# A change to a kernel

A Trainium2 kernel in raw Bass for eight cores. Each change is traced through the code before it is run; then its result is given, and at the end why.

## The inputs

From the reference program:

~~~python
D_MODEL = 1024
BATCH = 8
SEQ = 4096
DEPTH = 1
D_ATTN = D_MODEL // 2
D_LRU = D_MODEL - D_ATTN
DIFF_HEAD_DIM = 64
N_DIFF_HEADS = D_ATTN // (2 * DIFF_HEAD_DIM)
DIFF_V_DIM = 2 * DIFF_HEAD_DIM
Q_BLOCK = 128
NUM_BUCKETS = 32
MAX_DISTANCE = 128
LRU_BLOCKS = 8
LRU_BLOCK_DIM = D_LRU // LRU_BLOCKS
CONV_WIDTH = 4
LRU_C = 8.0
D_FF = int(math.ceil(D_MODEL * 8 / 3 / 256) * 256)
D_IN = 3 * D_ATTN + 2 * D_LRU
NORM_EPS = 1e-6
def setup_inputs(seed: int = 0) -> dict:
    key = jax.random.key(seed)
    ks = jax.random.split(key, 24)
    f32 = jnp.float32
    def nrm(k, shape, scale):
        return jax.random.normal(k, shape, f32) * scale
    def gain(k, shape):
        return 1.0 + 0.05 * jax.random.normal(k, shape, f32)
    u = jax.random.uniform(ks[13], (DEPTH, 2, D_LRU), f32, 0.9, 0.999)
    a0 = u ** (1.0 / LRU_C)
    lru_lambda = jnp.log(a0) - jnp.log1p(-a0)
    return {
        "x": jax.random.normal(ks[0], (BATCH, SEQ, D_MODEL), f32),
        "attn_norm_g": gain(ks[1], (DEPTH, D_MODEL)),
        "w_in": nrm(ks[2], (DEPTH, D_MODEL, D_IN), D_MODEL ** -0.5),
        "lambda_q1": nrm(ks[3], (DEPTH, DIFF_HEAD_DIM), 0.1),
        "lambda_k1": nrm(ks[4], (DEPTH, DIFF_HEAD_DIM), 0.1),
        "lambda_q2": nrm(ks[5], (DEPTH, DIFF_HEAD_DIM), 0.1),
        "lambda_k2": nrm(ks[6], (DEPTH, DIFF_HEAD_DIM), 0.1),
        "subln_g": gain(ks[7], (DEPTH, DIFF_V_DIM)),
        "rel_bias": nrm(ks[8], (NUM_BUCKETS, N_DIFF_HEADS), 0.5),
        "conv_w": nrm(ks[9], (DEPTH, CONV_WIDTH, D_LRU), CONV_WIDTH ** -0.5),
        "conv_b": nrm(ks[10], (DEPTH, D_LRU), 0.01),
        "w_rg": nrm(ks[11], (DEPTH, 2, LRU_BLOCKS, LRU_BLOCK_DIM, LRU_BLOCK_DIM), LRU_BLOCK_DIM ** -0.5),
        "b_rg": nrm(ks[12], (DEPTH, 2, D_LRU), 0.01),
        "w_ig": nrm(ks[14], (DEPTH, 2, LRU_BLOCKS, LRU_BLOCK_DIM, LRU_BLOCK_DIM), LRU_BLOCK_DIM ** -0.5),
        "b_ig": nrm(ks[15], (DEPTH, 2, D_LRU), 0.01),
        "lru_lambda": lru_lambda,
        "w_out": nrm(ks[16], (DEPTH, D_MODEL, D_MODEL), D_MODEL ** -0.5),
        "ffn_norm_g": gain(ks[17], (DEPTH, D_MODEL)),
        "w_gate": nrm(ks[18], (DEPTH, D_MODEL, D_FF), D_MODEL ** -0.5),
        "w_up": nrm(ks[19], (DEPTH, D_MODEL, D_FF), D_MODEL ** -0.5),
        "w_down": nrm(ks[20], (DEPTH, D_FF, D_MODEL), D_FF ** -0.5),
        "final_norm_g": gain(ks[21], (D_MODEL,)),
    }
~~~

## The kernel

This version passes the check below. Parts that the changes do not touch are left out, as marked.

~~~python
import math
import contextlib
import numpy as np
import ml_dtypes
import concourse.bass as bass
import concourse.mybir as mybir
from concourse.bass_utils import run_bass_kernel_spmd
F32 = mybir.dt.float32
BF16 = mybir.dt.bfloat16
ALU = mybir.AluOpType
AF = mybir.ActivationFunctionType
AXX = mybir.AxisListType.X
P = 128
T = 4096
D = 1024
NT = T // P
TB = 512
NB = T // TB
DC = D // P
D_IN = 2560
D_FF = 2816
FC = D_FF // P
NH = 4
EPS = 1e-6
LAMBDA_INIT = 0.8 - 0.6 * math.exp(-0.3 * 0)
GV_LEN = 1280
STRIP_W = 1153
PC_G1, PC_G2, PC_CW, PC_CB, PC_BR, PC_BI, PC_LL, PC_SG = 0, 8, 16, 32, 36, 44, 52, 60
CC_NLAM, CC_SG, CC_CS, CC_CS2 = 0, 1, 2, 10
UNITS = [(h, qb) for qb in range(NB - 1, -1, -1) for h in range(NH)]
NU = len(UNITS)
NSTEP = NU * NT
NPT = 6
LAG = 3
VW = 130
OCOLS = 3 * 129
OUT = [(w, s) for w in range(2) for s in range(4)]
def is_near(g):
    u, kt = divmod(g, NT)
    delta = kt * P - UNITS[u][1] * TB
    return -218 < delta < 602
NEAR_BEFORE = [0]
for _g in range(NSTEP):
    NEAR_BEFORE.append(NEAR_BEFORE[-1] + (1 if is_near(_g) else 0))
def close_at(u):
    qb = UNITS[u + 1][1]
    return 1 if qb >= 2 else (7 if qb == 0 else 11)
class Chain:
    def __init__(self, sem):
        self.sem = sem
        self.n = 0
    def link(self, ins):
        self.n += 1
        ins.then_inc(self.sem, 1)
        return self.n
class Kern:
    pass
def dram_tensors(k, nc):
    def din(name, shape, dt=F32):
        return nc.dram_tensor(name, list(shape), dt, kind="ExternalInput").ap()
    def scratch(name, shape, dt=BF16):
        return nc.dram_tensor(name, list(shape), dt, kind="Internal").ap()
# ... lines 63 to 75 left out
    k.out_d = nc.dram_tensor("out", [T, D], F32, kind="ExternalOutput").ap()
# ... lines 77 to 85 left out
    k.gv_t = nc.dram_tensor("gv_scr", [NH, GV_LEN], F32, kind="Internal")
# ... lines 87 to 91 left out
COLS = {"X": 1536, "V": 1024, "K": 512, "G": 2048, "Q": 0}
def pool_consts(k, pool):
    pool.memset(k.hal[:], 0.0).then_inc(k.s_zero, 1)
    for i in range(2):
        pool.memset(k.XR[i][:, TB + 3:TB + 4], 0.0).then_inc(k.s_zero, 1)
    for what in "XVKG":
        c0 = COLS[what]
        pool.dma_start(out=k.w_in[:, :, c0:c0 + 512], in_=k.w_in_v[:, :, c0:c0 + 512]).then_inc(k.d_win[what], 16)
    pool.dma_start(out=k.wbd[:], in_=k.wbd_d).then_inc(k.d_wbd, 16)
    pool.dma_start(out=k.w_in[:, :, 0:512], in_=k.w_in_v[:, :, 0:512]).then_inc(k.d_win["Q"], 16)
    pool.memset(k.Vt[:, :, :, P:P + 1], 1.0)
def load_x(k, sp, t):
    if t >= XT:
        sp.wait_ge(k.s_nb, t - XT + 1)
    sp.dma_start(out=k.xt[t % XT][:], in_=k.x_d[t * P:(t + 1) * P, :]).then_inc(k.d_xt[t % XT], 16)
def sp_consts(k, sp):
    load_x(k, sp, 0)
    sp.dma_start(out=k.prm[:], in_=k.prm_d).then_inc(k.d_prm, 16)
    sp.dma_start(out=k.ident[:], in_=k.ident_d).then_inc(k.d_prm, 16)
    for t in range(1, 4):
        load_x(k, sp, t)
    sp.dma_start(out=k.lamv, in_=k.lamv_d).then_inc(k.d_lam, 16)
    for t in range(4, 8):
        load_x(k, sp, t)
    sp.wait_ge(k.s_gv, 3)
    sp.dma_start(out=k.gv_t.ap(), in_=k.gv_sb).then_inc(k.d_gv, 16)
def gv_cols(n):
    return min(512, GV_LEN - n * 512)
def gv_bank(k, n):
    return k.pj[3][0:NH, :] if n == 2 else k.pzt[0:NH, n, :]
def pe_consts(k, pe):
    pe.wait_ge(k.d_rel, 32)
    for n in range(3):
        m = pe.matmul(gv_bank(k, n)[:, 0:gv_cols(n)], lhsT=k.relb[:], rhs=k.oh[:, n * 512:n * 512 + gv_cols(n)], start=True, stop=True)
    m.then_inc(k.s_gvm, 1)
# ... lines 127 to 149 left out
DVE_CONSTS = 8
def act_loads(k, act):
    act.dma_start(out=k.relb[:], in_=k.relb_d).then_inc(k.d_rel, 16)
    act.dma_start(out=k.oh, in_=k.oh_d).then_inc(k.d_rel, 16)
def act_consts(k, act):
    act.wait_ge(k.d_prm, 32)
    act.activation(out=k.tmpc[:, 4:12], in_=k.prm[:, PC_LL:PC_LL + 8], func=AF.Exp, scale=-1.0).then_inc(k.s_act0, 1)
    act.wait_ge(k.s_act0, 1)
    act.activation(out=k.tmpc[:, 4:12], in_=k.tmpc[:, 4:12], func=AF.Ln, bias=1.0).then_inc(k.s_act0, 1)
    act.wait_ge(k.s_dve0, 4)
    act.activation(out=k.tmpc[:, 2:4], in_=k.tmpc[:, 0:2], func=AF.Exp).then_inc(k.s_act0, 1)
XT = 4
RING = 3
GROUPS = [(w, c) for w, cs in (("X", (0, 1)), ("V", (0, 1)), ("X", (2, 3)), ("V", (2, 3)), ("K", (0, 1, 2, 3)),
                               ("G", (0, 1, 2, 3)), ("Q", (0, 1, 2, 3))) for c in cs]
NG = len(GROUPS)
def group(i, what, c):
    return NG * i + GROUPS.index((what, c))
def bank(k, what, c):
    return k.pj[GROUPS.index((what, c)) % 4]
def width(i):
    return TB + 1 if i == NB - 1 else TB
def first(i):
    return 1 if i == 0 else 0
def tokens(i):
    return slice(i * TB - 1 + first(i), i * TB - 1 + width(i))
TURN_AFTER = (5, 8, 10, 12)
def wait_kept(k, pe, i, what, c):
    pe.wait_ge({"X": k.s_xev, "V": k.s_vk, "K": k.s_kk, "G": k.s_gk, "Q": k.s_qk}[what], 4 * i + c + 1)
# ... lines 179 to 200 left out
def pool_front(k, pool):
    def gated(m, d):
        W = width(m // 4)
        pool.wait_ge(k.s_ri, 4 * m + 2 * d + 2)
        I = k.I[:, m % 4, d, 0:W]
        pool.tensor_tensor(out=I, in0=I, in1=k.XC[:, m % 4, 0:W], op=ALU.mult).then_inc(k.s_ix, 1)
    for m in range(4 * NB):
        for d in range(2):
            gated(m, d)
        if 2 <= m < 2 + 2 * FRONT_CASTS and m % 2 == 0:
            cast(k, pool, (m - 2) // 2)
def pe_front(k, pe):
    def turn(t):
        pe.wait_ge(k.s_nb, t + 1)
        if t >= 2:
            pe.wait_ge(k.s_nT, t - 1)
        for j in range(DC):
            m = pe.transpose(out=k.ptr[t % 2][:, j, :], in_=k.nb[t % 2][:, j * P:(j + 1) * P], identity=k.ident[:])
        m.then_inc(k.s_tr, 1)
    def project(i, what, c, j0=0, n=DC):
        if j0 == 0:
            wait_group(i, what, c)
# ... lines 223 to 233 left out
    def wait_group(i, what, c):
        g = GROUPS.index((what, c))
        if g >= 4:
            wait_kept(k, pe, i, *GROUPS[g - 4])
        elif i:
            wait_kept(k, pe, i - 1, *GROUPS[NG + g - 4])
        if i == 0 and c == 0:
            pe.wait_ge(k.d_win[what], 16)
        if i == 0 and g == 3:
            pe.wait_ge(k.s_gv, 3)
    def gate(i, r):
# ... lines 245 to 252 left out
        else:
            pe.wait_ge(k.s_ri, max(q - 1, 16 * i))
            pe.matmul(k.pzt[:, 2 * (q % 2), :], lhsT=w, rhs=k.XCb[:, c, 0:TB], start=True, stop=True)
            g = pe.matmul(k.pzt[:, 2 * (q % 2) + 1, 0:1], lhsT=w, rhs=k.XCb[:, c, TB:TB + 1], start=True, stop=True)
# ... lines 257 to 274 left out
def act_front(k, act):
    own = Chain(k.s_st)
    squared = {}
    def square(t):
        act.wait_ge(k.d_xt[t % XT], 16 * (t // XT + 1))
        if t >= 2:
            act.wait_ge(k.s_tr, t - 1 if t < 4 else 4 * (t // 4))
            act.wait_ge(own.sem, squared[t - 2])
        squared[t] = own.link(act.activation(out=k.nb[t % 2][:], in_=k.xt[t % XT][:], func=AF.Square, accum_out=k.stat[:, t:t + 1]))
    def rstd(t, n):
        act.wait_ge(own.sem, own.n)
        own.link(act.activation(out=k.stat[:, NT + t:NT + t + n], in_=k.stat[:, t:t + n], func=AF.Ln, scale=1.0 / D, bias=EPS))
        act.wait_ge(own.sem, own.n)
        act.activation(out=k.stat[:, 2 * NT + t:2 * NT + t + n], in_=k.stat[:, NT + t:NT + t + n], func=AF.Exp,
                       scale=-0.5).then_inc(k.s_rstd, 1)
    def keep_v(i, c):
        act.wait_ge(k.s_pj, group(i, "V", c) + 1)
        act.copy(out=k.Vt[:, 4 * i + c, :, 0:P], in_=bank(k, "V", c)[:].rearrange("p (h d) -> p h d", h=NH)).then_inc(k.s_vk, 1)
    def keep_g(i, c):
        act.wait_ge(k.s_pj, group(i, "G", c) + 1)
        if i:
            act.wait_ge(k.d_st[c], 32 * i)
        act.activation(out=k.st[c][:], in_=bank(k, "G", c)[:], func=AF.Gelu_apprx_tanh).then_inc(k.s_gk, 1)
    def sigmoid(i, r):
        c, d, typ = r // 4, r % 4 // 2, r % 2
# ... lines 300 to 310 left out
    def decay(m):
        b, c = divmod(m, 4)
        W = width(b)
# ... lines 314 to 327 left out
    def root(m):
        U = k.U[:, m % RING, :, 0:width(m // 4)]
        act.wait_ge(k.s_sq, 2 * (m + 1))
        act.activation(out=U, in_=U, func=AF.Ln, scale=-1.0, bias=1.0).then_inc(k.s_ln, 1)
        act.wait_ge(k.s_ln, m + 1)
        act.activation(out=U, in_=U, func=AF.Exp, scale=0.5).then_inc(k.s_le, 1)
# ... lines 334 to 365 left out
def dve_front(k, dve):
    own = Chain(k.s_lru)
    def scale(t):
        dve.wait_ge(k.s_rstd, t + 1 if t < 4 else 4 + t // 4)
        if t >= 2:
            dve.wait_ge(k.s_tr, t - 1)
        dve.tensor_scalar(out=k.nb[t % 2][:], in0=k.xt[t % XT][:], scalar1=k.stat[:, 2 * NT + t:2 * NT + t + 1], scalar2=None,
                          op0=ALU.mult).then_inc(k.s_nb, 1)
    def keep_turned(t):
        i, s = divmod(t, 4)
        dve.wait_ge(k.s_tr, t + 1)
        if i >= 2 and s == 0:
            dve.wait_ge(k.s_pj, NG * (i - 1))
        dve.tensor_tensor(out=k.nT[i % 2][:, :, s * P:(s + 1) * P], in0=k.ptr[t % 2][:],
                          in1=k.prm[:, PC_G1:PC_G1 + DC].unsqueeze(2).to_broadcast([P, DC, P]), op=ALU.mult).then_inc(k.s_nT, 1)
    def keep_x(i, c):
        X = k.XR[c % 2]
        dve.wait_ge(k.s_xc, 4 * i + c - 1) if 4 * i + c >= 2 else dve.wait_ge(k.s_zero, 3)
        if 4 * i + c >= 2:
            dve.wait_ge(own.sem, own.n)
        own.link(dve.tensor_copy(out=X[:, 0:3], in_=k.hal[:, c, :]))
        dve.wait_ge(k.s_pj, group(i, "X", c) + 1)
        dve.tensor_copy(out=X[:, 3:TB + 3], in_=bank(k, "X", c)[:]).then_inc(k.s_xev, 1)
    def conv(i, c):
        m = 4 * i + c
        W = width(i)
        X, XC = k.XR[c % 2], k.XC[:, c, 0:W]
# ... lines 393 to 407 left out
    def cast(i, c):
        m = 4 * i + c
        W = width(i)
        dve.wait_ge(k.s_xc, m + 1)
        if i:
            dve.wait_ge(k.s_g, 4 * (m - 3))
        dve.tensor_copy(out=k.XCb[:, c, 0:W], in_=k.XC[:, c, 0:W]).then_inc(k.s_xcb, 1)
    def scan(m):
        b, c = divmod(m, 4)
        W, cols = width(b), slice(first(b), width(b))
        U = k.U[:, m % RING, :, 0:W]
# ... lines 419 to 424 left out
        H = k.U[:, m % RING, 0, cols]
        dve.tensor_tensor_scan(out=H, data0=k.A[:, m % RING, 0, cols], data1=H, initial=k.carry[:, c:c + 1] if b else 0.0,
                               op0=ALU.mult, op1=ALU.add).then_inc(k.s_scan, 1)
    def carry(m):
        b, c = divmod(m, 4)
        W = width(b)
        dve.wait_ge(k.s_scan, m + 1)
        dve.tensor_copy(out=k.carry[:, c:c + 1], in_=k.U[:, m % RING, 0, W - 1:W]).then_inc(k.s_car, 1)
    def keep_k(i, c):
        dve.wait_ge(k.s_pj, group(i, "K", c) + 1)
        dve.tensor_copy(out=k.kT[:, c, i * TB:(i + 1) * TB], in_=bank(k, "K", c)[:]).then_inc(k.s_kk, 1)
    def keep_q(i, c):
        dve.wait_ge(k.s_pj, group(i, "Q", c) + 1)
        dve.wait_ge(k.d_st[c], 32 * i + 16)
        dve.tensor_scalar(out=k.st[c][:], in0=bank(k, "Q", c)[:], scalar1=0.125, scalar2=None, op0=ALU.mult).then_inc(k.s_qk, 1)
    dve.wait_ge(k.d_prm, 32)
    for t in range(4):
# ... lines 442 to 446 left out
    for i in range(NB + 1):
# ... lines 448 to 487 left out
        for c in range(4):
            if i + 1 < NB:
                keep_turned(t0 + c)
            if i < NB:
                keep_q(i, c)
            if i + 1 < NB and c < 2:
                scale(t0 + c + 2)
CASTS = [("out", r) for r in range(DC)] + [("gate", r) for r in range(DC)] + [("up", r) for r in range(DC)] + \
        [("down", r) for r in range(FC)]
FRONT_CASTS = 13
CAST_STEPS = [26 + 9 * n for n in range(11)] + [128 + 4 * n for n in range(22)]
def cast(k, pool, n):
    what, r = CASTS[n]
    src, dst = {"out": (k.w_out_d, k.w_out_b), "gate": (k.w_gate_d, k.w_gate_b), "up": (k.w_up_d, k.w_up_b),
                "down": (k.w_down_d, k.w_down_b)}[what]
    done = k.d_cast_down[r >= F0[1]] if what == "down" else k.d_cast[what]
    pool.dma_start(out=dst[r * P:(r + 1) * P, :], in_=src[r * P:(r + 1) * P, :]).then_inc(done, 16)
FH = (12, 10)
F0 = (0, 12)
USES = []
# ... lines 508 to 514 left out
NUSE = len(USES)
LOADS = [("out", eh, n2) for n2 in range(2) for eh in range(2)]
# ... lines 517 to 519 left out
    LOADS += [("down", _h, _n2, _t) for _n2 in range(2) for _t in range(3)]
NLOAD = len(LOADS)
WR = 6
HR = 5
FILL = 1.08
MM, TP = 0.216, 0.058
def use(i, *what):
    return NUSE * i + USES.index(what)
def load(i, *what):
    return NLOAD * i + LOADS.index(what)
def close_step(u):
    base = NT * (u + 1)
    if u == NU - 1:
        return base + 3
    return base + (close_at(u) if u < NH else max(close_at(u), 3))
def norm_step(u):
    return close_step(u) + (6 if u < NH else 4)
def turn_step(u):
    return close_step(u) + (10 if u < NH else 5)
def turned_step(u):
    return turn_step(u) + 1
def start_step(i):
    s = turned_step(NH * (i + 1) - 1) + 1
    return s + s % 2
FFN_FROM = start_step(0)
def slot(k, g):
    return k.ps_f if g < FFN_FROM and g % 2 else k.ps_s
def block(i):
    return NB - 1 - i
def scan_step(k, u):
    s = NT * u + (24 if UNITS[u][1] < 4 else 12)
    i = u // NH
    return max(s, k.at[use(i - 2, "U", FC - 1)] + 1) if i >= 2 else s
def resume(program, g, due):
    while due is not None and due <= g:
        due = next(program, None)
    return due
def sp_weave(k, sp):
    def load_q(u):
        h, qb = UNITS[u]
        if u >= 2:
            sp.wait_ge(k.s_s, NT * (u - 1))
        sp.dma_start(out=k.q2[u % 2][:], in_=k.q_s[:, h, qb * TB:(qb + 1) * TB]).then_inc(k.d_q[u % 2], 16)
    def load_strip(h):
        src = bass.AP(tensor=k.gv_t, offset=h * GV_LEN, ap=[[1, P], [1, STRIP_W]])
        sp.dma_start(out=k.strip32[:, h, :], in_=src).then_inc(k.d_strip[h], 16)
    def load_lru(u):
        i, c = divmod(u, 4)
        blk = slice(block(i) * TB, (block(i) + 1) * TB)
        if u:
            sp.wait_ge(k.s_y, u)
        for dst, src in ((k.A2, k.a_s), (k.U2, k.u_s), (k.H2, k.h_s), (k.G2, k.g_s)):
            sp.dma_start(out=dst[:], in_=src[:, c, blk]).then_inc(k.d_lru, 16)
    def weights():
        for i in range(NB):
            for what in LOADS:
                n = load(i, *what)
                yield k.at[k.last[n - WR]] if n >= WR else (60 + 10 * n if n < 4 else 130)
                if i == 0 and what in (("out", 0, 0), ("gate", 0), ("up", 0)):
                    sp.wait_ge(k.d_cast[what[0]], 16 * DC)
                if i == 0 and what[0] == "down" and what[2:] == (0, 0):
                    sp.wait_ge(k.d_cast_down[what[1]], 16 * FH[what[1]])
                if n >= WR:
                    sp.wait_ge(k.s_ffn, k.last[n - WR] + 1)
                if what[0] == "out":
                    _, eh, n2 = what
                    src = k.w_out_v[:, 4 * eh:4 * eh + 4, n2 * 512:(n2 + 1) * 512]
                    dst = k.wr[n % WR][:].rearrange("p (e n) -> p e n", e=4)
                elif what[0] == "down":
                    _, h, n2, t = what
                    f0, f1 = F0[h] + 4 * t, min(F0[h] + 4 * t + 4, F0[h] + FH[h])
                    src = k.w_down_v[:, f0:f1, n2 * 512:(n2 + 1) * 512]
                    dst = k.wr[n % WR][:].rearrange("p (e n) -> p e n", e=4)[:, 0:f1 - f0, :]
                else:
                    src = (k.w_gate_v if what[0] == "gate" else k.w_up_v)[:, :, what[1] * 256:(what[1] + 1) * 256]
                    dst = k.wr[n % WR][:].rearrange("p (j n) -> p j n", j=DC)
                sp.dma_start(out=dst, in_=src).then_inc(k.d_w[n % WR], 16)
    def tiles():
        for t in range(4 * NB + HR):
            if t >= HR:
                i, s = divmod(t - HR, 4)
                r0 = block(i) * TB + s * P
                yield k.at[use(i, "D", 1, 1, s)] + 5
                sp.wait_ge(k.s_ot, t - HR + 1)
                sp.dma_start(out=k.out_d[r0:r0 + P, :], in_=k.hblk[t % HR][:]).then_inc(k.d_ot[t % HR], 16)
            if t < 4 * NB:
                i, s = divmod(t, 4)
                r0 = block(i) * TB + s * P
                if t >= HR:
                    yield k.at[use((t - HR) // 4, "D", 1, 1, (t - HR) % 4)] + 6
                    sp.wait_ge(k.d_ot[t % HR], 16 * (t // HR))
                else:
# ... lines 612 to 617 left out
    load_q(1)
    for h in range(1, NH):
        load_strip(h)
    for p in range(RING):
# ... lines 622 to 629 left out
    for g in range(k.end):
        u, kt = divmod(g, NT)
        if g < NSTEP:
            if kt == 0 and 2 <= u + 1 < NU:
                load_q(u + 1)
            if u + 1 < NU and g == scan_step(k, u) + 3:
                load_lru(u + 1)
        w_due = resume(w, g, w_due)
# ... lines 638 to 640 left out
def pool_weave(k, pool):
    def rstd_heads(u):
        pool.wait_ge(k.s_var, u + 1)
        if u:
            pool.wait_ge(k.s_on, u)
        pool.tensor_scalar(out=k.rs[:], in0=k.var[:], scalar1=P * EPS, scalar2=None, op0=ALU.add).then_inc(k.s_eps, 1)
        pool.wait_ge(k.s_eps, u + 2)
        pool.tensor_tensor(out=k.rs[:], in0=k.rs[:], in1=k.mhalf[:], op=ALU.pow).then_inc(k.s_rstdo, 1)
    def rstd_tile(c, squares):
        pool.wait_ge(k.s_sq2, squares)
        own.link(pool.tensor_tensor(out=k.rsf[:, c:c + 1], in0=k.stat2[:, 2 * c:2 * c + 1], in1=k.stat2[:, 2 * c + 1:2 * c + 2],
                                    op=ALU.add))
        pool.wait_ge(own.sem, own.n)
        own.link(pool.tensor_scalar(out=k.rsf[:, c:c + 1], in0=k.rsf[:, c:c + 1], scalar1=D * EPS, scalar2=None, op0=ALU.add))
        pool.wait_ge(own.sem, own.n)
        pool.tensor_tensor(out=k.rsf[:, c:c + 1], in0=k.rsf[:, c:c + 1], in1=k.mhalf[:, 0:1], op=ALU.pow).then_inc(k.s_rsf, 1)
    def norms():
        for i in range(NB):
            for s in range(4):
                yield k.at[use(i, "O", s, 1)] + (2 if s == 3 else 3)
                rstd_tile(s, 16 * i + 2 * s + 2)
            for s in range(4):
                yield k.at[use(i, "D", 1, 1, s)] + 3
                rstd_tile(4 + s, 16 * i + 12 + s + 1)
    own = Chain(k.s_psum)
    pool.memset(k.mhalf[:], -0.5).then_inc(k.s_eps, 1)
    n = norms()
    due = next(n)
    for g in range(k.end):
        if g in CAST_STEPS:
            pool.wait_ge(k.s_pv, g - LAG)
            cast(k, pool, FRONT_CASTS + CAST_STEPS.index(g))
        v = min(g // NT, NU) - 1
        if v >= 0 and g == close_step(v) + 3:
            rstd_heads(v)
        due = resume(n, g, due)
def out_region(k, r):
    return k.ps_o[:, r // 3, (r % 3) * 129:(r % 3) * 129 + 129]
def pe_weave(k, pe):
    def scores(g):
        u, kt = divmod(g, NT)
        h, _ = UNITS[u]
        if g > FFN_FROM:
            pe.wait_ge(k.s_p, g)
        elif g >= 2:
            pe.wait_ge(k.s_p, g - 1)
        if kt == 0:
            pe.wait_ge(k.d_q[u % 2], 16 * (u // 2 + 1))
        for w in range(2):
            rows = slice(w * 64, (w + 1) * 64)
            m = pe.matmul(slot(k, g)[:, w, :], lhsT=k.kT[rows, h, kt * P:(kt + 1) * P], rhs=k.q2[u % 2][rows, :],
                          start=True, stop=True)
        m.then_inc(k.s_s, 1)
    def values(g):
        u, kt = divmod(g, NT)
        h, _ = UNITS[u]
        if is_near(g):
            pe.wait_ge(k.s_mul, NEAR_BEFORE[g] + 1)
        else:
            pe.wait_ge(k.s_p, g + 1)
        for r, (w, s) in enumerate(OUT):
            if kt == 0 and r % 3 == 0:
                if u:
                    pe.wait_ge(k.s_oo, 3 * (u - 1) + r // 3 + 1)
            m = pe.matmul(out_region(k, r), lhsT=k.PT[g % NPT][:, w, s * P:(s + 1) * P], rhs=k.Vt[:, kt, h, 0:129],
                          start=(kt == 0 and r % 3 == 0), stop=(kt == NT - 1 and r in (2, 5, 7)))
        m.then_inc(k.s_pv, 1)
    def turn(u):
        pe.wait_ge(k.s_on, u + 1)
        if u:
            pe.wait_ge(k.s_mixa, u)
        for s in range(4):
            t = pe.transpose(out=k.ps_t[:, s, :], in_=k.on[:, s, :], identity=k.ident[:])
        t.then_inc(k.s_tro, 1)
    k.at, k.bank, k.last = {}, {}, {}
    newest = [None] * 4
    def open_bank(r):
        free = range(4 if k.step > NSTEP else 2)
        b = min(free, key=lambda n: -1 if newest[n] is None else newest[n])
        if newest[b] is not None:
            pe.wait_ge(k.s_free, newest[b] + 1)
        elif b < 2:
            pe.wait_ge(k.s_p, FFN_FROM)
        else:
            pe.wait_ge(k.s_p, NSTEP)
        newest[b] = r
        k.bank[r] = (k.ps_f if b < 2 else k.ps_s)[:, b % 2, :]
        return k.bank[r]
    def end_use(r, m):
        m.then_inc(k.s_ffn, 1)
        k.at[r] = k.step
    def slot_of(i, *what):
        n = load(i, *what)
        pe.wait_ge(k.d_w[n % WR], 16 * (n // WR + 1))
        return slot_now(i, *what)
    def slot_now(i, *what):
        n = load(i, *what)
        return k.wr[n % WR][:].rearrange("p (j n) -> p j n", j=DC if what[0] in ("gate", "up") else 4)
    def ffn(i):
        mix = k.mix[i % 2]
        def out_projection(s, n2):
            r = use(i, "O", s, n2)
            bank = open_bank(r)
            for e in range(DC):
                w = (slot_of if s == 0 and e % 4 == 0 else slot_now)(i, "out", e // 4, n2)
                m = pe.matmul(bank, lhsT=mix[:, e, s * P:(s + 1) * P], rhs=w[:, e % 4, :], start=(e == 0), stop=(e == DC - 1))
                if e == DC - 1:
                    end_use(r, m)
                yield MM
            for eh in range(2):
                k.last[load(i, "out", eh, n2)] = r
        def turn_norm(s):
            while k.step < k.at[use(i, "O", s, 1)] + (4 if s == 3 else 5):
                yield None
            r = use(i, "T", s)
            bank = open_bank(r).bitcast(BF16).rearrange("p (j q) -> p j q", j=DC)
            pe.wait_ge(k.s_nb2, 4 * i + s + 1)
            for j in range(DC):
                m = pe.transpose(out=bank[:, j, :], in_=k.nb2[s % 2][:, j * P:(j + 1) * P], identity=k.ident[:])
                if j == DC - 1:
                    end_use(r, m)
                yield TP
        def gate_up(what, load_what, f):
            r = use(i, what, f)
            bank = open_bank(r)
            w = (slot_of if f % 2 == 0 else slot_now)(i, load_what, f // 2)
            for j in range(DC):
                m = pe.matmul(bank, lhsT=w[:, j, f % 2 * P:(f % 2 + 1) * P], rhs=mix[:, j, :], start=(j == 0), stop=(j == DC - 1))
                if j == DC - 1:
                    end_use(r, m)
                yield MM
            k.last[load(i, load_what, f // 2)] = r
        def down(h, n2, s):
            r = use(i, "D", h, n2, s)
            bank = open_bank(r)
            for f in range(FH[h]):
                if s == 0 and n2 == 0:
                    pe.wait_ge(k.s_free, use(i, "U", F0[h] + f) + 1)
                w = (slot_of if s == 0 and f % 4 == 0 else slot_now)(i, "down", h, n2, f // 4)
                m = pe.matmul(bank, lhsT=k.actT[:, f, s * P:(s + 1) * P], rhs=w[:, f % 4, :], start=(f == 0), stop=(f == FH[h] - 1))
                if f == FH[h] - 1:
                    end_use(r, m)
                yield MM
            for t in range(3):
                k.last[load(i, "down", h, n2, t)] = r
        while k.step < start_step(i):
            yield None
        pe.wait_ge(k.s_mixa, NH * (i + 1))
        pe.wait_ge(k.s_y, 4 * (i + 1))
        for s in range(3):
            yield from out_projection(s, 0)
            yield from out_projection(s, 1)
        yield from turn_norm(0)
        yield from out_projection(3, 0)
        yield from out_projection(3, 1)
        for s in range(1, 4):
            yield from turn_norm(s)
        while k.step < k.at[use(i, "T", 3)] + 2:
            yield None
        pe.wait_ge(k.s_free, use(i, "T", 3) + 1)
        for h in range(2):
            for f in range(F0[h], F0[h] + FH[h]):
                yield from gate_up("G", "gate", f)
                yield from gate_up("U", "up", f)
            for n2 in range(2):
                for s in range(4):
                    yield from down(h, n2, s)
    def ffns():
        for i in range(NB):
            yield from ffn(i)
    def fill(due):
        while due > 0:
            cost = next(filler, 0)
            if cost == 0:
                k.over = True
                return 0
            if cost is None:
                return 0
            due -= cost
        return due
    filler = ffns()
    k.over, k.step, due = False, 0, 0.0
    while not k.over:
        g = k.step
        if g < NSTEP:
            scores(g)
        v = min(g // NT, NU) - 1
        if v >= 0 and g == turn_step(v):
            turn(v)
        due = fill(due + FILL)
        if LAG <= g < NSTEP + LAG:
            values(g - LAG)
        k.step += 1
    k.end = k.step + 10
def act_weave(k, act):
    own = Chain(k.s_sq2)
    def strip(h):
        act.wait_ge(k.s_farb, 2 * (h + 1))
        act.activation(out=k.strip32[:, h, :], in_=k.strip32[:, h, :], func=AF.Exp).then_inc(k.s_strip, 1)
    def exponentials(g):
# ... lines 841 to 843 left out
        if is_near(g):
            n = NEAR_BEFORE[g]
            if n >= 2:
                act.wait_ge(k.s_mul, n - 1)
            act.activation(out=k.P32[n % 2][:], in_=slot(k, g)[:], func=AF.Exp).then_inc(k.s_p, 1)
        else:
            if g >= NPT:
                act.wait_ge(k.s_pv, g - NPT + 1)
            side = 1 if kt * P > qb * TB else 0
            act.activation(out=k.PT[g % NPT][:], in_=slot(k, g)[:], func=AF.Exp,
                           bias=k.farb[:, h, side:side + 1]).then_inc(k.s_p, 1)
    def square(r, t, c):
        act.wait_ge(k.s_free, r + 1)
        if own.n:
            act.wait_ge(own.sem, own.n)
        n2 = c % 2
        own.link(act.activation(out=k.tg[:, n2, :], in_=k.hblk[t % HR][:, n2 * 512:(n2 + 1) * 512], func=AF.Square,
                                accum_out=k.stat2[:, c:c + 1]))
    def tanh(i, f):
        r = use(i, "G", f)
        act.wait_ge(k.s_ffn, r + 1)
        act.wait_ge(own.sem, own.n)
        if f >= 2:
            act.wait_ge(k.s_free, use(i, "U", f - 2) + 1)
        act.activation(out=k.tg[:, f % 2, :], in_=k.bank[r], func=AF.Tanh, scale=0.5).then_inc(k.s_tanh, 1)
    def ffns():
        for i in range(NB):
            for s in range(4):
                for n2 in range(2):
                    r = use(i, "O", s, n2)
                    yield k.at[r] + (1 if s == 3 else 2)
                    square(r, 4 * i + s, 2 * s + n2)
            for h in range(2):
                for f in range(F0[h], F0[h] + FH[h]):
                    yield k.at[use(i, "G", f)]
                    tanh(i, f)
            for n2 in range(2):
                for s in range(4):
                    r = use(i, "D", 1, n2, s)
                    yield k.at[r] + 2
                    square(r, 4 * i + s, 8 + 2 * s + n2)
    strip(0)
    a = ffns()
    due = next(a)
    for g in range(k.end):
        if g < NSTEP:
            exponentials(g)
            u, kt = divmod(g, NT)
            if kt == 20 and u + 1 < NH:
                strip(u + 1)
        due = resume(a, g, due)
def dve_weave(k, dve):
    own = Chain(k.s_close)
    def add_bias(g):
        u, kt = divmod(g, NT)
        h, qb = UNITS[u]
        J = kt * P - qb * TB + 640
        if u < NH:
            dve.wait_ge(k.s_strip, h + 1)
        dve.wait_ge(k.s_p, g + 1)
        if g >= NPT:
            dve.wait_ge(k.s_pv, g - NPT + 1)
        dve.tensor_tensor(out=k.PT[g % NPT][:], in0=k.P32[NEAR_BEFORE[g] % 2][:],
                          in1=k.strip32[:, h, J:J - TB:-1].unsqueeze(1).to_broadcast([P, 2, TB]),
                          op=ALU.mult).then_inc(k.s_mul, 1)
    def keep_output(u):
        dve.wait_ge(k.s_pv, NT * (u + 1))
        if own.n:
            dve.wait_ge(own.sem, own.n)
            dve.wait_ge(k.s_var, u)
        for bank in range(3):
            n = 3 if bank < 2 else 2
            dve.tensor_copy(out=k.oo[:, 3 * bank:3 * bank + n, :],
                            in_=k.ps_o[:, bank, 0:129 * n].rearrange("p (r d) -> p r d", r=n)).then_inc(k.s_oo, 1)
    def divide(u):
        dve.wait_ge(k.s_oo, 3 * (u + 1))
        own.link(dve.reciprocal(out=k.rz[:], in_=k.oo[:, :, P:P + 1]))
        dve.wait_ge(own.sem, own.n)
        own.link(dve.tensor_scalar(out=k.rz[:, 4:8, :], in0=k.rz[:, 4:8, :], scalar1=k.cst[:, CC_NLAM:CC_NLAM + 1],
                                   scalar2=None, op0=ALU.mult))
        dve.wait_ge(own.sem, own.n)
        own.link(dve.tensor_tensor(out=k.oo[:, :, 0:P], in0=k.oo[:, :, 0:P], in1=k.rz[:].to_broadcast([P, 8, P]), op=ALU.mult))
    def subtract(u):
        dve.wait_ge(own.sem, own.n)
        own.link(dve.tensor_tensor(out=k.diff[:], in0=k.oo[:, 0:4, 0:P], in1=k.oo[:, 4:8, 0:P], op=ALU.add))
        dve.wait_ge(own.sem, own.n)
        own.link(dve.tensor_tensor(out=k.oo[:, 0:4, 0:P], in0=k.diff[:], in1=k.diff[:], op=ALU.mult))
    def variance(u):
        dve.wait_ge(own.sem, own.n)
        dve.reduce_sum(out=k.var[:], in_=k.oo[:, 0:4, 0:P], axis=AXX).then_inc(k.s_var, 1)
    def normalize(u):
        dve.wait_ge(k.s_rstdo, u + 1)
        if u:
            dve.wait_ge(k.s_tro, u)
        dve.tensor_tensor(out=k.on[:], in0=k.diff[:], in1=k.rs[:].unsqueeze(2).to_broadcast([P, 4, P]),
                          op=ALU.mult).then_inc(k.s_on, 1)
    def mix_free(u):
        if u >= 2 * NH:
            dve.wait_ge(k.s_ffn, use(u // NH - 2, "U", FC - 1) + 1)
    def keep_turned(u):
        i, h = divmod(u, NH)
        mix_free(u)
        dve.wait_ge(k.s_tro, u + 1)
        dve.tensor_scalar(out=k.mix[i % 2][:, h, :], in0=k.ps_t[:].rearrange("p s q -> p (s q)"),
                          scalar1=k.cst[:, CC_SG:CC_SG + 1], scalar2=None, op0=ALU.mult).then_inc(k.s_mixa, 1)
    def far_bias(h):
        dve.wait_ge(k.d_strip[h], 16)
        for i, cc in enumerate((0, STRIP_W - 1)):
            dve.tensor_copy(out=k.farb[:, h, i:i + 1], in_=k.strip32[:, h, cc:cc + 1]).then_inc(k.s_farb, 1)
    def backward(u):
        i, c = divmod(u, 4)
        mix_free(u)
        dve.wait_ge(k.d_lru, 64 * (u + 1))
        if i:
            dve.wait_ge(k.s_car2, u - 3)
        dve.tensor_tensor_scan(out=k.U2[:, ::-1], data0=k.A2[:, ::-1], data1=k.U2[:, ::-1],
                               initial=k.carry2[:, c:c + 1] if i else 0.0, op0=ALU.mult, op1=ALU.add).then_inc(k.s_scan2, 1)
    def add_forward(u):
        c = u % 4
        dve.wait_ge(k.s_scan2, u + 1)
        dve.tensor_copy(out=k.carry2[:, c:c + 1], in_=k.U2[:, 0:1]).then_inc(k.s_car2, 1)
        dve.tensor_tensor(out=k.H2[:], in0=k.H2[:], in1=k.U2[:], op=ALU.add).then_inc(k.s_h2, 1)
    def gated(u):
        i, c = divmod(u, 4)
        dve.wait_ge(k.s_car2, u + 1)
        dve.wait_ge(k.s_h2, u + 1)
        dve.tensor_tensor(out=k.mix[i % 2][:, 4 + c, :], in0=k.H2[:], in1=k.G2[:], op=ALU.mult).then_inc(k.s_y, 1)
    def add_residual(r, t, n2):
        cols = slice(n2 * 512, (n2 + 1) * 512)
        dve.wait_ge(k.s_ffn, r + 1)
        dve.tensor_tensor(out=k.hblk[t % HR][:, cols], in0=k.hblk[t % HR][:, cols], in1=k.bank[r],
                          op=ALU.add).then_inc(k.s_free, 1)
    def scale(i, s):
        t = 4 * i + s
        dve.wait_ge(k.s_rsf, 8 * i + s + 1)
        if t >= 2:
            dve.wait_ge(k.s_ffn, use((t - 2) // 4, "T", (t - 2) % 4) + 1)
        dve.tensor_scalar(out=k.nb2[s % 2][:], in0=k.hblk[t % HR][:], scalar1=k.rsf[:, s:s + 1], scalar2=math.sqrt(D),
                          op0=ALU.mult, op1=ALU.mult).then_inc(k.s_nb2, 1)
    def keep_norm(i, s):
        r = use(i, "T", s)
        dve.wait_ge(k.s_ffn, r + 1)
        dve.tensor_tensor(out=k.mix[i % 2][:, :, s * P:(s + 1) * P],
                          in0=k.bank[r].bitcast(BF16).rearrange("p (j q) -> p j q", j=DC),
                          in1=k.prm[:, PC_G2:PC_G2 + DC].unsqueeze(2).to_broadcast([P, DC, P]), op=ALU.mult).then_inc(k.s_free, 1)
    def finish(i, s):
        t = 4 * i + s
        dve.wait_ge(k.s_rsf, 8 * i + 4 + s + 1)
        dve.wait_ge(k.s_gfin, 1)
        dve.scalar_tensor_tensor(out=k.hblk[t % HR][:], in0=k.hblk[t % HR][:], scalar=k.rsf[:, 4 + s:5 + s],
                                 in1=k.gfin[:], op0=ALU.mult, op1=ALU.mult).then_inc(k.s_ot, 1)
    def ffns():
        def out_tile(i, s, n2):
            t = 4 * i + s
            r = use(i, "O", s, n2)
            if n2 == 0:
                dve.wait_ge(k.d_h[t % HR], 16 * (t // HR + 1))
            add_residual(r, t, n2)
        yield 100
        dve.wait_ge(k.d_gfin, 16)
        dve.tensor_scalar(out=k.gfin[:], in0=k.gfin[:], scalar1=math.sqrt(D), scalar2=None, op0=ALU.mult).then_inc(k.s_gfin, 1)
        for i in range(NB):
            for s in range(4):
                for n2 in range(2):
                    yield k.at[use(i, "O", s, n2)]
                    out_tile(i, s, n2)
                if s:
                    yield k.at[use(i, "O", s - 1, 1)] + 4
                    scale(i, s - 1)
                if s == 2:
                    yield k.at[use(i, "T", 0)]
                    keep_norm(i, 0)
            for s in (1, 2):
                yield k.at[use(i, "T", s)]
                keep_norm(i, s)
            yield k.at[use(i, "O", 3, 1)] + 3
            scale(i, 3)
            yield k.at[use(i, "T", 3)]
            keep_norm(i, 3)
            for h in range(2):
                for f in range(F0[h], F0[h] + FH[h]):
                    r = use(i, "G", f)
                    yield k.at[r]
                    dve.wait_ge(k.s_tanh, FC * i + f + 1)
                    dve.scalar_tensor_tensor(out=k.tg[:, f % 2, :], in0=k.tg[:, f % 2, :], scalar=1.0, in1=k.bank[r],
                                             op0=ALU.add, op1=ALU.mult).then_inc(k.s_free, 1)
                    r = use(i, "U", f)
                    yield k.at[r]
                    dve.wait_ge(k.s_ffn, r + 1)
                    dve.wait_ge(k.s_free, r)
                    dve.scalar_tensor_tensor(out=k.actT[:, f - F0[h], :], in0=k.tg[:, f % 2, :], scalar=0.5, in1=k.bank[r],
                                             op0=ALU.mult, op1=ALU.mult).then_inc(k.s_free, 1)
                for n2 in range(2):
                    for s in range(4):
                        r = use(i, "D", h, n2, s)
                        yield k.at[r]
                        add_residual(r, 4 * i + s, n2)
                        if h == 1 and n2 == 1 and s:
                            yield k.at[use(i, "D", 1, 1, s - 1)] + 4
                            finish(i, s - 1)
            yield k.at[use(i, "D", 1, 1, 3)] + 4
            finish(i, 3)
    far_bias(0)
    d = ffns()
    due = next(d)
    for g in range(k.end):
        u, kt = divmod(g, NT)
        v = min(u, NU) - 1
        if g < NSTEP:
            if u == 0 and kt == 20:
                for h in range(1, NH):
                    far_bias(h)
            if g == scan_step(k, u):
                backward(u)
            elif g == scan_step(k, u) + 1:
                add_forward(u)
            elif g == scan_step(k, u) + 2:
                gated(u)
            if 0 <= v < NH and kt == 1:
                keep_output(v)
            if is_near(g):
                add_bias(g)
        if v >= 0:
            if g == close_step(v):
                divide(v)
            elif g == close_step(v) + 1:
                subtract(v)
            elif g == close_step(v) + 2:
                variance(v)
            elif g == norm_step(v):
                normalize(v)
            elif g == turned_step(v):
                keep_turned(v)
        due = resume(d, g, due)
        if v >= NH and g == NT * (v + 1) + 2:
            keep_output(v)
def build_nc():
    nc = bass.Bass("TRN2", target_bir_lowering=False)
    k = Kern()
    dram_tensors(k, nc)
    pe, act, dve, pool, sp = nc.tensor, nc.scalar, nc.vector, nc.gpsimd, nc.sync
    es = contextlib.ExitStack()
    with es:
        def sem(name):
            return es.enter_context(nc.semaphore(name))
        def left(st, name, shape, dt=F32):
            return st.enter_context(nc.sbuf_tensor("sb_" + name, list(shape), dt, side="left"))
        def right(st, name, shape, dt=F32):
            return st.enter_context(nc.sbuf_tensor("sb_" + name, list(shape), dt, side="right"))
        def psum(st, name, shape, dt=F32):
            return st.enter_context(nc.psum_tensor("ps_" + name, list(shape), dt))
# ... lines 1095 to 1109 left out
        k.d_st = [sem("d_st%d" % i) for i in range(4)]
        k.d_q, k.d_strip = [sem("d_q%d" % i) for i in range(2)], [sem("d_strip%d" % i) for i in range(NH)]
        k.d_lru = sem("d_lru")
        k.s_strip, k.s_scan2, k.s_car2, k.s_h2, k.s_y = sem("strip"), sem("scan2"), sem("carry2"), sem("h2"), sem("y_lru")
        k.s_farb, k.s_s, k.s_p, k.s_pv, k.s_mul = sem("far_bias"), sem("scores"), sem("exponentials"), sem("values"), sem("biased")
        k.s_oo, k.s_close, k.s_var, k.s_eps = sem("oo"), sem("close"), sem("variance"), sem("var_eps")
        k.s_rstdo, k.s_on, k.s_tro, k.s_mixa = sem("rstd_o"), sem("on"), sem("turned"), sem("mixA")
        k.d_gfin, k.s_gfin = sem("d_gfin"), sem("gfin")
        k.d_h, k.d_ot = [sem("d_h%d" % i) for i in range(HR)], [sem("d_ot%d" % i) for i in range(HR)]
        k.d_w = [sem("d_w%d" % i) for i in range(WR)]
        k.s_ffn, k.s_free, k.s_tanh, k.s_nb2, k.s_ot = sem("ffn"), sem("free"), sem("tanh"), sem("nb2"), sem("ot")
        k.s_sq2, k.s_psum, k.s_rsf = sem("squares"), sem("pool_sum"), sem("rstd_f")
        k.prm = left(es, "prm", [P, 64])
        k.ident = left(es, "ident", [P, P], BF16)
        k.cst = left(es, "cst", [P, 48])
        st_kv = contextlib.ExitStack()
        k.kT = left(st_kv, "kT", [P, NH, T], BF16)
        k.Vt = left(st_kv, "Vt", [P, NT, NH, VW], BF16)
        with contextlib.ExitStack() as st:
            k.wbd = right(st, "wbd", [P, 16, P], BF16)
            k.w_in = right(st, "w_in", [P, DC, D_IN], BF16)
            k.xt = [right(st, "xt%d" % i, [P, D]) for i in range(XT)]
            k.nb = [right(st, "nb%d" % i, [P, D], BF16) for i in range(2)]
            k.nT = [right(st, "nT%d" % i, [P, DC, TB], BF16) for i in range(2)]
            k.st = [right(st, "st%d" % i, [P, TB], BF16) for i in range(4)]
            k.stat = right(st, "stat", [P, 3 * NT])
# ... lines 1136 to 1146 left out
            k.oh = k.XC[0:32].rearrange("p a b -> p (a b)")[:, 0:GV_LEN]
            k.gv_sb = k.A[0:NH].rearrange("p a b c -> p (a b c)")[:, 0:GV_LEN]
            k.lamv = k.U[:, 0, 0, 0:256]
            k.tmpl = k.U[:, 0, 0, 256:320]
            k.pj = [psum(st, "pj%d" % i, [P, TB]) for i in range(4)]
            k.pzt = psum(st, "pzt", [P, 4, TB])
            k.ptr = [k.pzt[:, 2 + i, :].bitcast(BF16).rearrange("p (j q) -> p j q", j=DC) for i in range(2)]
            pool_consts(k, pool)
            sp_consts(k, sp)
# ... lines 1156 to 1162 left out
        with st_kv, contextlib.ExitStack() as st:
            k.strip32 = left(st, "strip32", [P, NH, STRIP_W])
            k.farb = left(st, "farb", [P, NH, 2])
            k.q2 = [right(st, "q2_%d" % i, [P, TB], BF16) for i in range(2)]
            k.mix = [right(st, "mix%d" % i, [P, DC, TB], BF16) for i in range(2)]
            k.PT = [right(st, "PT%d" % i, [P, 2, TB], BF16) for i in range(NPT)]
            k.P32 = [right(st, "P32_%d" % i, [P, 2, TB]) for i in range(2)]
# ... lines 1170 to 1172 left out
            k.on = right(st, "on", [P, 4, P], BF16)
            k.var = right(st, "var", [P, 4])
            k.rs = right(st, "rs", [P, 4])
            k.mhalf = right(st, "mhalf", [P, 4])
            k.A2, k.U2, k.H2 = (right(st, n, [P, TB]) for n in ("A2", "U2", "H2"))
            k.G2 = right(st, "G2", [P, TB], BF16)
            k.carry2 = right(st, "carry2", [P, 4])
            k.hblk = [right(st, "hblk%d" % i, [P, D]) for i in range(HR)]
            k.nb2 = [right(st, "nb2_%d" % i, [P, D], BF16) for i in range(2)]
            k.actT = right(st, "actT", [P, FH[0], TB], BF16)
            k.wr = [right(st, "wr%d" % i, [P, 2048], BF16) for i in range(WR)]
            k.tg = right(st, "tg", [P, 2, TB])
            k.stat2 = right(st, "stat2", [P, 16])
            k.rsf = right(st, "rsf", [P, 8])
            k.gfin = right(st, "gfin", [P, D])
            k.ps_s = psum(st, "s", [P, 2, TB])
            k.ps_f = psum(st, "f", [P, 2, TB])
            k.ps_o = psum(st, "o", [P, 3, TB])
            k.ps_t = psum(st, "t", [P, 4, P], BF16)
            pe_weave(k, pe)
            sp_weave(k, sp)
            pool_weave(k, pool)
            act_weave(k, act)
            dve_weave(k, dve)
    return nc
def t5_bucket_np(rel):
    half = 16
    ret = np.where(rel > 0, half, 0)
    n = np.abs(rel)
    max_exact = half // 2
    nf = np.maximum(n, 1).astype(np.float32)
    large = max_exact + (np.log(nf / max_exact) / math.log(128 / max_exact) * (half - max_exact)).astype(np.int32)
    large = np.minimum(large, half - 1)
    return ret + np.where(n < max_exact, n, large)
def host_constants():
    m = np.arange(GV_LEN)
    bucket = t5_bucket_np(m - 640)
    oh = np.zeros((32, GV_LEN), np.float32)
    oh[bucket, m] = 1.0
    ident = np.eye(P, dtype=np.float32).astype(ml_dtypes.bfloat16)
    return oh, ident
def pack_inputs(inp):
    f = np.float32
    prm = np.zeros((P, 64), f)
    prm[:, 0:8] = inp["attn_norm_g"][0].reshape(DC, P).T
    prm[:, 8:16] = inp["ffn_norm_g"][0].reshape(DC, P).T
    cw = inp["conv_w"][0]
    prm[:, 16:32] = cw.reshape(4, 4, P).transpose(2, 1, 0).reshape(P, 16)
# ... lines 1221 to 1225 left out
    lamv = np.zeros((P, 256), f)
    lamv[:, 0:64] = inp["lambda_q1"][0][None]
    lamv[:, 64:128] = inp["lambda_k1"][0][None]
    lamv[:, 128:192] = inp["lambda_q2"][0][None]
    lamv[:, 192:256] = inp["lambda_k2"][0][None]
    gfin = np.ascontiguousarray(np.broadcast_to(inp["final_norm_g"][None, :], (P, D))).astype(f)
    wbd = np.zeros((P, 16, P), f)
    for d in range(2):
# ... lines 1234 to 1262 left out
~~~

## The check

Each version is built for the chip and then run in the instruction-level simulator with its race detector on. The run must end, and the outputs must be finite and agree with the reference within bounds. A version can fail by a data race, a semaphore race, a deadlock, NaN or inf, wrong values, a read of memory that it has not written, or a refusal by the build. The simulator fills memory that was never written with NaN and refuses most reads of bytes that still belong to an earlier tile. The race detector takes semaphore waits and drains, with what follows from them, as order. Queue order serves between TensorE's matmuls and transposes, except in the row-tile case below; on another engine it does not order a compute instruction's write after an earlier compute instruction's read, whatever the distance. It also counts as data races, when nothing orders them, two engines on one PSUM bank and 32-partition quadrant, reads included; two matmuls from different row tiles of one tiling mode into one bank and quadrant; and two Pool instructions in which different Q7 cores both read or both write the same 16 partitions, the cores being counted from each operand's start partition. A wait on an engine's compute instruction covers its earlier compute instructions. Most reads of SBUF or PSUM bytes last written under another tensor's name are refused, padding included.

## Change 1, to the kernel above

~~~diff
--- before.py
+++ after.py
@@ -535,7 +535,7 @@
 def norm_step(u):
     return close_step(u) + (6 if u < NH else 4)
 def turn_step(u):
-    return close_step(u) + (10 if u < NH else 5)
+    return close_step(u) + (10 if u < NH else 6)
 def turned_step(u):
     return turn_step(u) + 1
 def start_step(i):
@@ -543,7 +543,7 @@
     return s + s % 2
 FFN_FROM = start_step(0)
 def slot(k, g):
-    return k.ps_f if g < FFN_FROM and g % 2 else k.ps_s
+    return k.ps_f if k.in_f[g] else k.ps_s
 def block(i):
     return NB - 1 - i
 def scan_step(k, u):
@@ -680,10 +680,14 @@
     def scores(g):
         u, kt = divmod(g, NT)
         h, _ = UNITS[u]
-        if g > FFN_FROM:
-            pe.wait_ge(k.s_p, g)
-        elif g >= 2:
-            pe.wait_ge(k.s_p, g - 1)
+        spare = g < FFN_FROM or k.spare_from <= g < k.spare_to
+        k.in_f[g] = spare and g > 0 and not k.in_f[g - 1]
+        if k.in_f[g] and newest[0] is not None:
+            pe.wait_ge(k.s_free, max(newest[0], newest[1]) + 1)
+        before = last_scores[k.in_f[g]]
+        if before is not None:
+            pe.wait_ge(k.s_p, before + 1)
+        last_scores[k.in_f[g]] = g
         if kt == 0:
             pe.wait_ge(k.d_q[u % 2], 16 * (u // 2 + 1))
         for w in range(2):
@@ -709,19 +713,25 @@
         pe.wait_ge(k.s_on, u + 1)
         if u:
             pe.wait_ge(k.s_mixa, u)
+        if k.turned_norm is not None:
+            pe.wait_ge(k.s_free, k.turned_norm + 1)
+        k.turns = u + 1
         for s in range(4):
             t = pe.transpose(out=k.ps_t[:, s, :], in_=k.on[:, s, :], identity=k.ident[:])
         t.then_inc(k.s_tro, 1)
-    k.at, k.bank, k.last = {}, {}, {}
+    k.at, k.bank, k.last, k.in_f = {}, {}, {}, {}
+    k.spare_from, k.spare_to = 0, 0
+    k.turned_norm, k.turns = None, 0
+    last_scores = {False: None, True: None}
     newest = [None] * 4
     def open_bank(r):
         free = range(4 if k.step > NSTEP else 2)
         b = min(free, key=lambda n: -1 if newest[n] is None else newest[n])
         if newest[b] is not None:
             pe.wait_ge(k.s_free, newest[b] + 1)
-        elif b < 2:
-            pe.wait_ge(k.s_p, FFN_FROM)
-        else:
+        if b < 2 and last_scores[True] is not None:
+            pe.wait_ge(k.s_p, last_scores[True] + 1)
+        elif b >= 2:
             pe.wait_ge(k.s_p, NSTEP)
         newest[b] = r
         k.bank[r] = (k.ps_f if b < 2 else k.ps_s)[:, b % 2, :]
@@ -750,10 +760,14 @@
             for eh in range(2):
                 k.last[load(i, "out", eh, n2)] = r
         def turn_norm(s):
-            while k.step < k.at[use(i, "O", s, 1)] + (4 if s == 3 else 5):
+            while k.step < k.at[use(i, "O", s, 1)] + (7 if s == 3 else 5):
                 yield None
             r = use(i, "T", s)
-            bank = open_bank(r).bitcast(BF16).rearrange("p (j q) -> p j q", j=DC)
+            bank = k.bank[r] = k.ps_t
+            pe.wait_ge(k.s_mixa, k.turns)
+            if k.turned_norm is not None:
+                pe.wait_ge(k.s_free, k.turned_norm + 1)
+            k.turned_norm = r
             pe.wait_ge(k.s_nb2, 4 * i + s + 1)
             for j in range(DC):
                 m = pe.transpose(out=bank[:, j, :], in_=k.nb2[s % 2][:, j * P:(j + 1) * P], identity=k.ident[:])
@@ -793,9 +807,11 @@
         yield from turn_norm(0)
         yield from out_projection(3, 0)
         yield from out_projection(3, 1)
+        k.spare_from, k.spare_to = k.step + 1, NSTEP
         for s in range(1, 4):
             yield from turn_norm(s)
-        while k.step < k.at[use(i, "T", 3)] + 2:
+        k.spare_to = k.at[use(i, "T", 3)] + 2
+        while k.step < k.spare_to:
             yield None
         pe.wait_ge(k.s_free, use(i, "T", 3) + 1)
         for h in range(2):
@@ -944,7 +960,7 @@
         i, h = divmod(u, NH)
         mix_free(u)
         dve.wait_ge(k.s_tro, u + 1)
-        dve.tensor_scalar(out=k.mix[i % 2][:, h, :], in0=k.ps_t[:].rearrange("p s q -> p (s q)"),
+        dve.tensor_scalar(out=k.mix[i % 2][:, h, :], in0=k.ps_t[:, 0:4, :].rearrange("p s q -> p (s q)"),
                           scalar1=k.cst[:, CC_SG:CC_SG + 1], scalar2=None, op0=ALU.mult).then_inc(k.s_mixa, 1)
     def far_bias(h):
         dve.wait_ge(k.d_strip[h], 16)
@@ -984,7 +1000,7 @@
         r = use(i, "T", s)
         dve.wait_ge(k.s_ffn, r + 1)
         dve.tensor_tensor(out=k.mix[i % 2][:, :, s * P:(s + 1) * P],
-                          in0=k.bank[r].bitcast(BF16).rearrange("p (j q) -> p j q", j=DC),
+                          in0=k.bank[r][:],
                           in1=k.prm[:, PC_G2:PC_G2 + DC].unsqueeze(2).to_broadcast([P, DC, P]), op=ALU.mult).then_inc(k.s_free, 1)
     def finish(i, s):
         t = 4 * i + s
@@ -1007,6 +1023,9 @@
                 for n2 in range(2):
                     yield k.at[use(i, "O", s, n2)]
                     out_tile(i, s, n2)
+                if i and s == 0:
+                    yield k.at[use(i - 1, "D", 1, 1, 3)] + 4
+                    finish(i - 1, 3)
                 if s:
                     yield k.at[use(i, "O", s - 1, 1)] + 4
                     scale(i, s - 1)
@@ -1016,7 +1035,7 @@
             for s in (1, 2):
                 yield k.at[use(i, "T", s)]
                 keep_norm(i, s)
-            yield k.at[use(i, "O", 3, 1)] + 3
+            yield k.at[use(i, "O", 3, 1)] + 5
             scale(i, 3)
             yield k.at[use(i, "T", 3)]
             keep_norm(i, 3)
@@ -1041,8 +1060,8 @@
                         if h == 1 and n2 == 1 and s:
                             yield k.at[use(i, "D", 1, 1, s - 1)] + 4
                             finish(i, s - 1)
-            yield k.at[use(i, "D", 1, 1, 3)] + 4
-            finish(i, 3)
+        yield k.at[use(NB - 1, "D", 1, 1, 3)] + 4
+        finish(NB - 1, 3)
     far_bias(0)
     d = ffns()
     due = next(d)
@@ -1188,7 +1207,7 @@
             k.ps_s = psum(st, "s", [P, 2, TB])
             k.ps_f = psum(st, "f", [P, 2, TB])
             k.ps_o = psum(st, "o", [P, 3, TB])
-            k.ps_t = psum(st, "t", [P, 4, P], BF16)
+            k.ps_t = psum(st, "t", [P, DC, P], BF16)
             pe_weave(k, pe)
             sp_weave(k, sp)
             pool_weave(k, pool)
~~~

### Trace

1. The diff in order.
 - `turn_step`: +6 instead of +5 for u >= NH. `start_step` follows.
 - `slot`: reads `k.in_f[g]` instead of parity.
 - `scores`: sets `in_f`, adds an `s_free` wait before ps_f, and waits on `s_p` for the last scores in the same slot.
 - `turn`: extra `s_free` wait, records `k.turns`.
 - Initial state; `open_bank` waits on `s_p` for the last ps_f scores.
 - `turn_norm`: uses ps_t instead of a ps_f bank, with waits on `s_mixa` and `s_free`; T3 comes at +7.
 - `ffn`: sets `spare_from` and `spare_to`.
 - DVE: `keep_turned` reads `ps_t[:, 0:4, :]`, `keep_norm` reads `k.bank[r][:]`, `finish(i-1, 3)` moves behind O(0,0) and O(0,1) of block i, `scale(i, 3)` comes at +5.
 - ps_t becomes [P, 8, 128] BF16.

2. PSUM space and operands. ps_t takes 8*128*2 = 2048 bytes, one bank; 2+2+3+1 = 8 banks, which fits. Transposes write bf16 there, as they did into the bitcast bank, and all eight j are written before `keep_norm` reads. Its only other input is prm in SBUF, so one PSUM tensor input remains. `ps_t[:, 0:4, :]` is contiguous, so the rearrange is a plain view.

3. Is `in_f` defined before use? `pe_weave` builds its whole stream first; `scores(g)` sets `in_f[g]` for every g < 1024 before calling `slot`. ACT then reads a complete dictionary.

4. Scores early: g=0 in ps_s, g=1 in ps_f, alternating. FFN_FROM: `close_step(3)` = 129, turn 139, turned 140, start 141 rounded to 142. g=141 is in ps_f; g=142 is not spare, so ps_s, waiting for `s_p` >= 141 (exp of 140). The first `open_bank` waits for `s_p` >= 142, exp of 141. Reads of ps_f are over before O(0,0) writes.

5. Step times. FILL/MM is 5 matmuls a step. Block 0 from 142: O(0,0) at 143, O(0,1) 145, O(1,1) 148, O(2,1) 151, T0 151, O(3,0) 153, O(3,1) 155, T1 155. `spare_from` = 156. T2 at 156, T3 at 155+7 = 162, `spare_to` 164, gate from 164. G, U and D hold 528 matmuls, 105.6 steps, so D(1,1,3) is at 269. Block 1 follows from about 269.6, as `start_step(1)` = 268.

6. Spare window: do scores in ps_f collide with O banks? scores(156) takes ps_f and waits `s_free` >= max(newest)+1, the residual of O(3,1). `s_free` is raised by DVE alone; PE order O0..O2, T0, O3, T1..T3 matches the DVE order, so the count is consistent. scores(157) goes to ps_s waiting on exp 155. At 164, G0 waits for `s_p` past the last ps_f scores (at most 163). Row tiles: w=0 and w=1 go to separate banks, and every change between scores and full-array matmuls in ps_f passes a wait on a reader that itself waited for the writer. Closed.

7. Does that wait close a cycle? The residual of O(3,1) lies at DVE step 155, after `scale(1)` at 152 and `keep_norm(0)`. DVE step 155 needs at most exp(155), whose scores precede. No cycle.

8. ps_t shared by turns and norms. `turn` waits `s_mixa` >= u and the latest T's `s_free`; `turn_norm` waits `s_mixa` >= `k.turns` and the previous T. Every write follows the DVE read before it, and PSUM bank overlap between PE and DVE is thereby excluded.

9. Could those waits deadlock? T1 at PE 155 needs `keep_norm(0)`, DVE step 152. T2 at 156 needs `scale(2)` and `keep_norm(1)`, both at DVE step 155. T3 at 162 needs `scale(3)`, at 160; Pool's sum is at 157, ACT's square at 156. All earlier.

10. A T issued in the very step of a turn would wait for `keep_turned` one DVE step later, behind `add_bias` of unissued scores. Do they coincide? T3 comes at about 289, 416, 544, 672, 808, 935; the next turns are `turn(8)` = 297, 425, 553, 681, 817 (`close_at` 11), 941 (`close_at` 7). T0..T2 come earlier than T3 and after the preceding turn, which precedes `start_step`. None coincides. Block 7 runs after `turn(31)` at 1033.

11. `turn_step` +6: normalize remains at +4, `keep_turned` at +7, start after it. `s_on` precedes the turn.

12. Moved `finish(i-1, 3)`: SP's store stands at at[D(1,1,3)]+5 and waits on `s_ot`. Does SP then withhold something that O(0,1) of block i needs? Usually the blocks abut: D at 269, O(0,1) near 272, finish at 273, store at 274.

13. The wide gap is block 5: block 4 ends near 779, `start_step(5)` is 768+11+8 rounded to 788, O(0,1) at 791. SP stops at 784 until the finish. Needed before 791: the four out loads, of which the last depends on `down(1,1,0)` and is issued at at[D(1,1,3)], 779; q for unit 24, issued at 736. lru(24), needed at 792, is issued near 763. Next are `load_lru(25)` at 795 and `load_q(25)`, whose kt=0 is at 768. Nothing required falls between. Closed, though the generator lines around the SP tail are partly left out.

14. Residual tiles: O(0,*) of block i uses tile 4i, whose slot needs the store of 4i-5, which is (i-2, 3), finished a block earlier. Tile 4i+1 needs (i-1, 0), stored earlier on SP. Tile 4i+4 needs (i-1, 3) only in block i+1. `finish` touches slot (4i-1)%5, not 4i%5. rsf column 7 is rewritten only after later DVE residuals, through `s_free` and `s_sq2`. No race.

15. Tail: after NSTEP the banks 2 and 3 wait for `s_p` >= 1024; `finish(7, 3)` is yielded once after the loop at at[D]+4, and `k.end` is ten steps beyond the last. The store is reached.

16. Weighing: no fault was met. The riskiest access is scores into ps_f inside the spare window, closed by `pe.wait_ge(k.s_free, max(newest[0], newest[1]) + 1)` on entry and by the `s_p` wait in `open_bank` on exit; the riskiest order is SP's store against the moved finish, closed by the step numbers. The forecast is a pass.

Verdict before the run: it passes the check (chance of passing: 85 in 100).

### Result

The version passed the check. It also gave the right result on a Trainium2 chip.

## Why change 1 passed

A near version deadlocked:

~~~text
DeadlockException: Deadlock detected!
simulate(): machine quiescent with 5 timeline(s) still parked — deadlock:
  Core 0: DVE waits for ACT, ACT waits for DVE.
  Core 0: DVE is stuck at I-31084 (EventSemaphore, just before kernel.py:922): exponentials (Sem175) is 400 and must be >= 401. ACT I-27394 (Activation, kernel.py:864) would add 1, but comes 5 instructions after I-27389, where ACT is stuck; 623 more instructions would add to it.
[cut]
~~~

From that version to this one:

~~~diff
--- before.py
+++ after.py
@@ -1024,4 +1024,7 @@
                     yield k.at[use(i, "O", s, n2)]
                     out_tile(i, s, n2)
+                if i and s == 0:
+                    yield k.at[use(i - 1, "D", 1, 1, 3)] + 4
+                    finish(i - 1, 3)
                 if s:
                     yield k.at[use(i, "O", s - 1, 1)] + 4
@@ -1058,6 +1061,6 @@
                             yield k.at[use(i, "D", 1, 1, s - 1)] + 4
                             finish(i, s - 1)
-            yield k.at[use(i, "D", 1, 1, 3)] + 4
-            finish(i, 3)
+        yield k.at[use(NB - 1, "D", 1, 1, 3)] + 4
+        finish(NB - 1, 3)
     far_bias(0)
     d = ffns()
~~~

The riskiest place is the seam between blocks on DVE. In the near version `finish(i, 3)`, due at `k.at[use(i, "D", 1, 1, 3)] + 4`, stood ahead of the next block's residuals in the same in-order generator. ACT's `square` for O(0,0) is due at `k.at[r] + 2` and waits for that residual's `s_free`. If O(0,0) ends one step after D(1,1,3), the square falls one step before the finish.

The message fits. DVE waits for exponentials >= 401, which is `add_bias(400)` (u=12, kt=16, delta 0, near). ACT is stuck five instructions before the activation that would raise it. In floating point, 1.08 less five times 0.216 stays just above zero, so `while due > 0` issues six matmuls in the first step of a run and five in each later one. Counted so from the gate's start at 291, D ended at 396 and O(0,0) at 397. ACT then parks in `square` at step 399, and DVE reaches the residual only in step 400, where `add_bias(400)` runs first. ACT's stuck line is not named.

Here `finish(i - 1, 3)` follows both `out_tile` calls, so at the seam of 396 the residual stands only behind `finish(i - 1, 2)`, due at 398, and runs before the square at 399. The finish needs only the earlier squares and Pool's sum. The kernel before change 1 also had the old order; its T3 came three steps earlier, and likely that timing avoided the cycle (not run). The rule, queue order on DVE and ACT plus waits, comes from code and message.

The trace in hindsight. The forecast was right, but the deciding cycle was not traced. Steps 12 and 13 test the moved `finish` only against SP's store and loads; no step sets ACT's `square` of O(0,0) against DVE's residual, the pair that deadlocked in the near version. Step 12's numbers for the first seam hold. D at 269 leaves three matmuls of that step, so O(0,0) ends at 270 and its square at 272 also falls one step before a finish at 273. Step 273 (u=8, kt=17, delta -384) has no `add_bias`, however, so the near order passes there; the later seam at 396 is the one that fails.

Steps 5 and 13 each put an O(0,1) one step late: with six matmuls in the first step of a run it ends at 144, not 145, and at 790, not 791. No conclusion of the trace turns on that step. The recounts of 142, 528 matmuls, 164, 269, 788 and 795 agree with the code. Step 6 rests partly on the left-out `USES` order, step 13 on left-out SP lines. The result settles both, and the bank-sharing doubts of steps 8 to 10.

To carry over. When work is moved within an in-order generator at a block seam, compare the step of each consumer's blocking wait on another engine with the step at which its producer can run behind the moved item. Do this for every block's phase, not only the first.
